# A change to a kernel

A Trainium2 kernel in raw Bass. Each change is traced through the code before it is run; then its result is given, and at the end why.

## The inputs

From the reference program:

~~~python
D_MODEL = 1024
BATCH = 1
SEQ = 256
DEPTH = 2
N_A_LAYERS = (DEPTH + 1) // 2
N_C_LAYERS = DEPTH // 2
D_FF = 4 * D_MODEL
EPS = 1e-6
NEG = -1e30
CONV_WIDTH = D_MODEL // 2
CONV_GROUPS = 8
CONV_K = 3
MLA_HEADS = 8
MLA_NOPE = 64
MLA_ROPE = 32
MLA_V = 64
MLA_KV_RANK = 256
MLA_Q_RANK = 3 * MLA_KV_RANK
ROPE_THETA = 10000.0
MLA_Q_BLOCK = 128
A_IN = 3 * CONV_WIDTH + MLA_Q_RANK + MLA_KV_RANK + MLA_ROPE
A_MIX = CONV_WIDTH + MLA_HEADS * MLA_V
NSA_HEADS = 16
NSA_GROUPS = 4
NSA_REP = NSA_HEADS // NSA_GROUPS
NSA_DH = 64
CMP_LEN = 32
CMP_STRIDE = 16
SLC_LEN = 64
N_SEL = 16
WINDOW = 512
NSA_Q_BLOCK = 32
FORCE_BONUS = 1e4
KV_W = NSA_GROUPS * NSA_DH
C_MIX = NSA_HEADS * NSA_DH
C_IN = C_MIX + 6 * KV_W + 3 * NSA_HEADS
CHUNK = 64
N_META = 16
PAD_FRONT = 128 - N_META
Q_BLOCK = 128
NORM_EPS = 1e-6
NEG_INF = -1e30
A_HEADS = 8
A_DIM = 64
IDX_HEADS = 8
IDX_DIM = 64
IDX_SCALE = (IDX_DIM ** -0.5) * (IDX_HEADS ** -0.5)
TOPK_MAX = 256
B_HEADS = 4
B_DK = 64
B_DV = 128
def setup_inputs(seed=0):
    out = dict(first_inputs(seed))
    for name, value in second_inputs(seed + 1).items():
        if name != "x":
            out[name + "_2"] = value
    return out
def setup_inputs(seed=0):
    import zlib
    import numpy as np
    out = dict(_drawn_inputs(seed))
    spreads = {}
    factors = {'a_q_norm': 6.515,
     'a_kv_norm': 4.178,
     'c_cmp_pe_k': 8.0,
     'rel_bias_2': 8.0,
     'norm_g_2': 3.895,
     'final_g_2': 2.878,
     'gla_gate_b_2': 5.421}
    for name, (base, spread) in spreads.items():
        noise = np.random.default_rng([zlib.crc32(name.encode()), seed]).standard_normal(out[name].shape)
        drawn = base * np.exp(spread * noise) if base else spread * noise
        out[name] = __import__('jax').numpy.asarray(drawn.astype(out[name].dtype))
    for name, factor in factors.items():
        out[name] = (out[name] * factor).astype(out[name].dtype)
    return out
~~~

## The kernel

This version passes the check below. Parts that the changes do not touch are left out, as marked.

~~~python
from collections import namedtuple
from contextlib import ExitStack
import numpy as np
import concourse.bass as bass
from concourse import mybir
F32 = mybir.dt.float32
F32R = mybir.dt.float32r
ALU = mybir.AluOpType
ACT = mybir.ActivationFunctionType
AX = mybir.AxisListType
P = 128
SEQ, D = 256, 1024
KD = D // P
# ... lines 14 to 18 left out
D_FF = 4 * D
FF_STEP = 4
FF_STEPS = D_FF // P // FF_STEP
MLA_H, MLA_NOPE, MLA_ROPE, MLA_QD = 8, 64, 32, 96
CONV_W = 512
Q_RANK, KV_RANK = 768, 256
NSA_H, NSA_G, NSA_R, DH = 16, 4, 4, 64
CMP_LEN, CMP_STRIDE = 32, 16
N_CMP = (SEQ - CMP_LEN) // CMP_STRIDE + 1
# ... lines 28 to 36 left out
CH_AT = [0] + [META + CHUNK * c for c in range(SEQ // CHUNK)]
CH_N = [META] + [CHUNK] * (SEQ // CHUNK)
# ... lines 39 to 44 left out
X1 = slice(META, TT)
CHUNK_TILES = 16
RING = 3
HALF = CHUNK_TILES // 2
SPLITS = 6
class Plan:
# ... lines 51 to 59 left out
    def count(self):
        halves = max(i for i, tile in enumerate(self.tiles) if tile is not None) // HALF + 1
        last = [max(i for i in range(HALF * h, HALF * h + HALF) if self.tiles[i] is not None) + 1
                for h in range(halves)]
        self.half_end = {n: h for h, n in enumerate(last)}
        self.done, parts = {}, 0
# ... lines 66 to 71 left out
        self.last = last
# ... lines 73 to 77 left out
def weight_plan():
# ... lines 79 to 87 left out
        for m, cols in enumerate(col_sets):
# ... lines 89 to 104 left out
    def mlp(layer):
# ... lines 106 to 109 left out
        def down(j):
# ... lines 111 to 137 left out
    kv = NSA_H * DH
# ... lines 139 to 144 left out
    for which in "kv":
# ... lines 146 to 186 left out
def pack_weights(inputs, tiles):
    out = np.zeros((len(tiles) // CHUNK_TILES, P, CHUNK_TILES, P), np.float32)
    for n, t in enumerate(tiles):
        if t is None:
# ... lines 191 to 197 stand in the diff
            place[:len(rows), :len(cols)] = inputs[name][lead][rows[0]:rows[-1] + 1][:, cols]
    return out.reshape(-1, P, CHUNK_TILES * P)
PARAMS = {}
def param_plan():
    at = 0
# ... lines 203 to 213 left out
        at, n = PARAMS[name]
# ... lines 215 to 231 left out
def constants():
# ... lines 233 to 239 left out
    half = MLA_ROPE // 2
# ... lines 241 to 247 left out
    src = i.copy()
# ... lines 249 to 308 left out
    at, places = 0, {}
# ... lines 310 to 316 left out
        at, n = places[name]
        out[:a.shape[0], at:at + n] = a
    return out
class Evacuations:
    def __init__(self):
        self.bank, self.done, self.before = {}, {}, {}
        self.n = {"dve": 0, "act": 0}
    def stage(self, banks, products):
        last = {}
        for i, (group, by, *place) in enumerate(products):
            b = place[0] if place else banks[i % len(banks)]
            self.n[by] += 1
            self.bank[group], self.done[group] = b, (by + "_evac", self.n[by])
            self.before[group] = last.get(b)
            last[b] = group
        return self
def evacuation_plan():
    def of(name, n, by):
        return [((name, i), by[i % len(by)]) for i in range(n)]
    dve, act = ["dve"], ["act"]
    e = Evacuations()
    def at(name, i, by, b):
        return (name, i), by, b
    e.stage((), [at("a_cq", i, "dve", i) for i in range(3)]
            + [at("a_ckv", 0, "dve", 3), at("a_kr", 0, "dve", 4), at("a_gc", 0, "dve", 5), at("a_gc", 1, "dve", 0),
               at("a_swap", 0, "dve", 1), at("a_u", 0, "dve", 2),
# ... lines 343 to 351 stand in the diff
    e.stage((2, 0, 4, 5, 3, 1, 6), of("b_small", 1, dve) + of("b_iq", 4, dve) + aq[0:2] + of("g_gate", 2, dve)
            + of("b_iw", 1, dve) + of("b_dist", 2, act) + aq[2:4] + of("g_q", 2, dve) + of("g_k", 2, dve) + of("g_v", 3, act)
            + [kd[0], att[0], kd[1], att[1], ak[0], kd[2], att[2], kd[3], att[3], att[4], ak[1]] + of("g_new", N_CH - 1, dve)
            + ak[2:4] + of("g_out", GLA_H, act) + of("b_av", 3, act) + of("g_norm", GLA_H, dve)
            + [(gate, "dve", (3, 5)[n % 2]) for n, gate in enumerate(gates)])
# ... lines 357 to 365 left out
SEMAPHORES = (
# ... lines 367 to 373 left out
    "post_squared post_paired post_summed post_root x_added "
    "inner_squared inner_summed inner_root inner_scaled inner_rounded inner_low "
    "unit_scored unit_biased unit_topped unit_exped unit_weighted unit_turned unit_copied unit_weighed "
# ... lines 377 to 383 stand in the diff
    "iw_turned silu_tanh d_scored d_biased d_topped d_exped d_weighted d_turned d_copied d_weighed "
# ... lines 385 to 392 left out
        self.plan, self.banks = plan, banks
# ... lines 394 to 396 left out
    def emptied(self, *group):
        name, value = self.banks.done[group]
        return self.all[name], value
class Tiles:
    def __init__(self, nc, ctx, n_c1, n_c2, places, places2):
        def sb(name, shape, where=ctx, dtype=F32):
            return where.enter_context(nc.sbuf_tensor(name, shape, dtype))
# ... lines 404 to 411 stand in the diff
        self.zero_one = sb("zero_one", [P, 2])
        self.xT = sb("residual", [P, KD, TT])
        self.h_high = sb("operand_high", [P, KD, TT], dtype=F32R)
        self.h_low = sb("operand_low", [P, KD, TT], dtype=F32R)
        self.sq = sb("squares", [P, KD, TT])
        self.mT = sb("branch_out", [P, KD, TT])
        self.cols = sb("norm_columns", [P, 8])
# ... lines 419 to 446 left out
                    self.c_zT = sb("c_z", [64, 2, NSA_G, SEQ], blocks)
                self.c_y_low = sb("c_y_low", [P, KD, SEQ], own, F32R)
                self.c_blk = sb("c_blocks", [P, 2, NSA_G, N_CMP, 16], own)
# ... lines 450 to 452 left out
                self.c_kcz = sb("c_kc", [P, 2, NSA_G, N_CMP], own)
                self.c_vcb = sb("c_vc", [P, NSA_G, NSA_R, DH], own)
                self.c_kz = sb("c_k", [P, 2, 2, NSA_G, SEQ], own)
                self.c_val = sb("c_v", [P, 2, 2 * NSA_G * DH], own)
                self.c_gates = sb("c_gates", [P, 2, 3 * NSA_H], own)
                self.c_qT = sb("c_q", [P, KD, SEQ], own)
# ... lines 459 to 522 left out
    def bank(self, b, n=1):
        return self.psum[:, 512 * b:512 * (b + n)]
    def const(self, name):
        at, n = self.places[name]
        return self.con[:, at:at + n]
    def const2(self, name):
        at, n = self.places2[name]
        return self.con2[:, at:at + n]
    def param(self, name):
        at, n = PARAMS[name]
        return self.par[:, at:at + n]
class Order:
    def __init__(self, engine, sem):
        self.engine, self.sem, self.n = engine, sem, 0
    def step(self, ins):
        ins.then_inc(self.sem, 1)
        self.n += 1
    def after(self):
        self.engine.wait_ge(self.sem, self.n)
RAWS, PROBS, TURNED = 2, 4, 2
COLS = [(0, P), (P, 3 * P)]
UC = K1 + K2 + META
A_UNITS, C_UNITS = MLA_H, 2 * NSA_H
# ... lines 546 to 555 left out
PARTS = ((0, 1), (2, 3), (4, 5), (6,), (7,))
PART_OF = {part[-1]: n for n, part in enumerate(PARTS)}
# ... lines 558 to 567 left out
def sync_program(nc, t, s, weights, out_d, n_chunks):
    sp = nc.sync
    arrived = (s.chunk_arrived_0, s.chunk_arrived_1, s.chunk_arrived_2)
    for c in range(n_chunks):
# ... lines 572 to 574 left out
        if c >= RING:
            sp.wait_ge(s.weights_split, 2 * (c - RING + 1))
# ... lines 577 to 581 left out
class WeightRounder:
    def __init__(self, nc, t, s, plan):
        self.nc, self.t, self.s, self.plan, self.n = nc, t, s, plan, 0
    def upto(self, halves):
        nc, t, s = self.nc, self.t, self.s
        arrived = (s.chunk_arrived_0, s.chunk_arrived_1, s.chunk_arrived_2)
        while self.n < min(halves, self.plan.halves):
            n, chunk = self.n, self.n // 2
            raw = t.ring[:, chunk % RING, (n % 2) * HALF * P:(n % 2 + 1) * HALF * P]
# ... lines 591 to 597 stand in the diff
    def beyond(self, group, n):
        self.upto(self.plan.consumed_by(self.plan.end[group] + n) + SPLITS)
def scalar_program(nc, t, sig, x_d, params_d, const_d, const2_d):
    act, s = nc.scalar, sig.s
    bank = t.bank
    weights = WeightRounder(nc, t, s, sig.plan)
    own = Order(act, s.act_order)
    evacuated = [0]
    def emptied(ins, *group):
        evacuated[0] += 1
        assert sig.banks.done[group] == ("act_evac", evacuated[0]), group
        ins.then_inc(s.act_evac, 1)
    def bank_of(*group):
        return bank(sig.banks.bank[group])
# ... lines 612 to 617 left out
        own.step(act.activation(tmp, sums, ACT.Ln, bias=t.zero_one[:, 1:2], scale=1.0 / width))
# ... lines 619 to 622 left out
    def pre_root(norm, toks):
        act.wait_ge(s.pre_summed, PRE[norm] + 1)
        w = toks.stop - toks.start
# ... lines 626 to 638 stand in the diff
    def post_root(norm):
        act.wait_ge(s.post_summed, POST[norm] + 1)
        root(bank(POST_BANK[norm])[:, 0:SEQ], D, t.sq[:, KD - 2, X1], t.sq[:, KD - 1, X1]).then_inc(s.post_root, 1)
    def x_added(norm):
        def ready(k):
            act.wait_ge(s.x_added, KD * POST[norm] + k + 1)
        return ready
    def room_beyond(group, per):
        return lambda k: weights.beyond(group, per * max(k - 2, 0))
# ... lines 648 to 655 left out
    def mlp(layer, gain, before, last):
        hidden, relu, high, _ = t.mlp[layer]
        base, norm = 2 * FF_STEPS * layer, "mlp" + str(layer)
        round_first(norm, gain, X1, x_added(before), room_beyond(last, FF_STEP))
        def up(j):
            half = j % 2
            for pair in range(2):
# ... lines 663 to 667 left out
                act.activation(hidden[:, half, mine, :], relu[:, half, mine, :], ACT.Square).then_inc(s.hidden_squared, 1)
                if j >= 2 and pair == 0:
                    act.wait_ge(*sig.product("down", layer, j - 2, KD - 1))
                act.wait_ge(s.hidden_squared, n)
                act.copy(high[:, half, mine, :], hidden[:, half, mine, :]).then_inc(s.hidden_rounded, 1)
# ... lines 673 to 677 left out
        for m in range(KD):
            if m < KD - 2:
                weights.behind("down", layer, FF_STEPS - 1, m)
            if m in PART_OF:
                act.wait_ge(*sig.product("down", layer, FF_STEPS - 1, m))
                post_square(PARTS[PART_OF[m]], bank(DOWN_BANKS[PART_OF[m]]))
        post_root(norm)
    def causal_units(first, units, bufs, head_out, between=None, turned_too=None):
        raw, prob, turned, stat = bufs
        for i in range(units + 4):
# ... lines 688 to 698 left out
            if 0 <= u < units:
# ... lines 700 to 704 left out
                act.copy(turned[:, u % TURNED, :], bank(2 + u % 2)[:, 0:3 * P]).then_inc(s.unit_copied, 1)
            if i >= 4:
                head_out(i - 4)
    def mixer_a():
        def ready(k):
            act.wait_ge(s.x_loaded_0 if k < 4 else s.x_loaded_1, 16)
        def room(k):
# ... lines 712 to 726 left out
        for k in range(KD):
            if k == 4:
                weights.behind("a_gc", 1)
            src = t.a_qn[:, k, :] if k < 6 else t.a_kvn[:, k - 6, :]
            act.wait_ge(s.inner_scaled, k + 1)
            act.copy(t.a_c_high[:, k, :], src).then_inc(s.inner_rounded, 1)
        act.wait_ge(s.a_k_roped, 1)
        act.copy(t.a_kT[64:96, 0:MLA_H // 2, :],
                 t.a_kr[64:96, None, :].to_broadcast([32, MLA_H // 2, SEQ])).then_inc(s.a_k_spread_act, 1)
# ... lines 736 to 746 left out
        def between(i):
            if 1 <= i <= A_WOVEN_TO:
                weights.beyond(("a_v",), A_WOVEN * i)
            if i in (7, 9):
                act.wait_ge(*sig.emptied("a_gb", (i - 7) // 2))
                for k in (i - 7, i - 6):
                    act.copy(t.a_c_high[:, k, :], t.a_yc[:, k, :]).then_inc(s.y_rounded, 1)
        def head_out(u):
            if u % 2:
                act.wait_ge(s.unit_weighed, u + 1)
                act.copy(t.a_c_high[:, 4 + u // 2, :], bank(4 + u // 2 % 2)[:, 0:SEQ]).then_inc(s.y_rounded, 1)
# ... lines 758 to 764 stand in the diff
        for i in range(2):
            emptied(act.activation(t.c_val[:, i, :], bank_of("c_v", i), ACT.Copy, scale=t.cols[:, i:i + 1]), "c_v", i)
        weights.behind("c_gates", 0)
        weights.behind("c_q", 0)
# ... lines 769 to 779 stand in the diff
            if i % 4 == 0 and 4 <= i <= 24:
# ... lines 781 to 786 stand in the diff
                act.activation(by_tile, by_tile, ACT.Exp).then_inc(s.c_cmp_exped, 1)
        def turned_too(u):
            g, tile = u // 8, u % 8 - CMP_UNIT
            if tile in (0, 1):
                act.copy(t.c_pct[:, g, tile, :], bank(2 + u % 2)[:, CMP_COLS:CMP_COLS + P]).then_inc(s.c_cmp_copied, 1)
        def head_out(u):
            if u % 4 == 3:
                act.wait_ge(s.unit_weighed, C_FIRST + u + 1)
                act.copy(t.c_y_high[:, u // 4, :], bank(4 + u // 4 % 2)[:, 0:SEQ]).then_inc(s.y_rounded, 1)
# ... lines 796 to 814 left out
    def mixer_ab():
        last = ("down", 1, FF_STEPS - 1, KD - 1)
        ready, room = x_added("mlp1"), room_beyond(last, 5)
# ... lines 818 to 826 left out
        for half in range(2):
# ... lines 828 to 908 left out
        for i in range(DSA_H + 5):
            if i in GATE_AT:
                n = GATE_AT.index(i)
                name, src, m = gates[n]
# ... lines 913 to 934 left out
    def mixer_cd():
        gain = t.param("norm_g")[:, 8:16]
# ... lines 937 to 980 left out
        def log1p(h):
            place = t.s_ab[:, h % 2, :]
# ... lines 983 to 989 left out
            act.activation(place, place, ACT.Ln, bias=t.ones[:, 0:1]).then_inc(s.s_log1p, 1)
# ... lines 991 to 993 left out
        def sigmoid(g):
            name, src, part = (("e_gc", t.e_gc), ("e_gd", t.e_gd))[g // 2] + (g % 2,)
            place = t.e_sig[:, 2 * g:2 * g + 2, :]
            act.wait_ge(*sig.emptied(name, part))
# ... lines 998 to 1001 left out
            act.activation(place, place, ACT.Exp, scale=-1.0).then_inc(s.silu_tanh, 1)
        def round_head(h):
            act.wait_ge(s.heads_gated, GLA_H + h + 1)
            act.copy(t.y_high[:, h, :], t.sq[:, h, X1]).then_inc(s.y_rounded, 1)
        def round_pair(p):
            act.wait_ge(s.y_ready, 4 + p + 1)
            act.copy(t.y_high[:, 4 + p, :], t.mT[:, 4 + p, X1]).then_inc(s.y_rounded, 1)
# ... lines 1009 to 1029 left out
        gain = t.param("final_g")
        for m in range(KD):
            weights.behind("out", 3, m)
            if m in PART_OF:
                part = slice(PARTS[PART_OF[m]][0], m + 1)
                act.wait_ge(s.sum_added, KD + PART_OF[m] + 1)
                act.activation(t.sq[:, part, X1], t.xT[:, part, X1], ACT.Square).then_inc(s.pre_squared, 1)
        for m in range(2):
            act.activation(t.xT[:, m, X1], t.xT[:, m, X1], ACT.Copy, scale=gain[:, m:m + 1]).then_inc(s.final_gained, 1)
        pre_root("final", X1)
        for m in range(2, KD):
            act.activation(t.xT[:, m, X1], t.xT[:, m, X1], ACT.Copy, scale=gain[:, m:m + 1]).then_inc(s.final_gained, 1)
# ... lines 1042 to 1055 left out
class WeightSplitter:
    def __init__(self, nc, t, s, plan):
        self.nc, self.t, self.s, self.plan, self.n = nc, t, s, plan, 0
    def upto(self, halves):
        nc, t, s = self.nc, self.t, self.s
        while self.n < min(halves, self.plan.halves):
# ... lines 1062 to 1074 stand in the diff
    weights = WeightSplitter(nc, t, s, sig.plan)
    own = Order(dve, s.dve_order)
    evacuated = [0]
    def emptied(ins, *group):
        evacuated[0] += 1
        assert sig.banks.done[group] == ("dve_evac", evacuated[0]), group
        ins.then_inc(s.dve_evac, 1)
    def bank_of(*group):
        return bank(sig.banks.bank[group])
# ... lines 1084 to 1094 left out
    def pre_pair(norm, k, toks):
        dve.wait_ge(s.pre_squared, 4 * PRE[norm] + k // 2 + 1)
        dve.tensor_tensor(t.sq[:, k, toks], t.sq[:, k, toks], t.sq[:, k + 1, toks], ALU.add).then_inc(s.pre_paired, 1)
# ... lines 1098 to 1101 left out
    def first_lows(norm, gain, toks, add, room=None):
# ... lines 1103 to 1122 left out
    def post_part(norm, n, b, gain):
        dve.wait_ge(s.post_squared, len(PARTS) * POST[norm] + n + 1)
        k = PARTS[n][0]
        if len(PARTS[n]) == 2:
            dve.tensor_tensor(t.sq[:, k, X1], t.sq[:, k, X1], t.sq[:, k + 1, X1], ALU.add).then_inc(s.post_paired, 1)
# ... lines 1128 to 1133 left out
    def add_x(k):
# ... lines 1135 to 1137 left out
        for i in (k, k + 1):
            dve.tensor_tensor(t.xT[:, i, X1], t.xT[:, i, X1], t.mT[:, i, X1], ALU.add).then_inc(s.x_added, 1)
# ... lines 1140 to 1149 left out
    def mlp(layer, gain_pre, gain, before, last):
        hidden, relu, high, low = t.mlp[layer]
        base, norm = 2 * FF_STEPS * layer, "mlp" + str(layer)
# ... lines 1153 to 1179 left out
    def causal_units(first, units, bufs, bias, slope, gate, low, between=None):
        raw, prob, turned, stat = bufs
# ... lines 1182 to 1205 left out
        for i in range(units + 4):
# ... lines 1207 to 1210 left out
            if gate is not None and 0 <= i - 2 < units:
                own.after()
                place = stat[:, (i - 2) % PROBS, 4:6]
# ... lines 1214 to 1225 left out
    def mixer_a():
        gain = t.param("norm_mix_pre")[:, 0:8]
        def room(k):
# ... lines 1229 to 1231 left out
        rstd, both = t.mT[:, 0, X1], t.mT[:, 2, X1]
# ... lines 1233 to 1261 left out
        for k in range(KD):
            gain = gains[0][:, k:k + 1] if k < 6 else gains[1][:, k - 6:k - 5]
# ... lines 1264 to 1276 left out
        dve.tensor_tensor(t.a_kr[R, :], t.a_kr[R, :], t.a_qT[R, 0, :], ALU.add).then_inc(s.a_k_roped, 1)
        dve.wait_ge(s.a_k_roped, 1)
        dve.tensor_copy(t.a_kT[R, MLA_H // 2:MLA_H, :],
                        t.a_kr[R, None, :].to_broadcast([32, MLA_H // 2, SEQ])).then_inc(s.a_k_spread_dve, 1)
# ... lines 1281 to 1288 left out
        def convolve(k, ms):
            for m in ms:
                src, w = t.a_conv[:, m, k:k + SEQ], cw[:, 4 * k + m:4 * k + m + 1]
# ... lines 1292 to 1310 left out
        def rope(pair):
# ... lines 1312 to 1317 left out
            dve.tensor_tensor(q, q, t.a_rope[R, heads, :], ALU.add).then_inc(s.a_q_roped, 1)
        def keys(g):
            dve.wait_ge(*sig.product("a_k", g))
            heads = t.a_kT[0:64, 4 * g:4 * g + 4, :].rearrange("p (m h) t -> p m h t", h=2)
            dve.tensor_copy(heads[:, :, 0, :], pairs(bank_of("a_k", g)[0:64]))
            emptied(dve.tensor_copy(heads[:, :, 1, :], pairs(bank_of("a_k", g)[64:128])), "a_k", g)
# ... lines 1324 to 1355 left out
        def low_of(n, k, src):
            dve.wait_ge(s.y_rounded, n)
            dve.tensor_tensor(t.a_c_low[:, k, :], src, t.a_c_high[:, k, :].bitcast(F32), ALU.subtract).then_inc(s.y_low, 1)
# ... lines 1359 to 1362 left out
        out_project("a", 0, t.param("norm_mix_post")[:, 0:8])
    def mixer_c():
# ... lines 1365 to 1386 stand in the diff
                to = [t.c_kz[64 * half:64 * half + 64, g, half].rearrange("p (m h) t -> p m h t", h=2)[:, :, odd, :] for half in range(2)]
# ... lines 1388 to 1394 stand in the diff
        emptied(dve.tensor_tensor(t.mT[0:48, 2, X1], bank_of("c_gates", 0)[0:48, 0:SEQ], t.mT[0:48, 0, X1], ALU.mult), "c_gates", 0)
        weights.behind("c_gates", 0)
        def queries(m):
            dve.wait_ge(*sig.product("c_q", m))
            emptied(dve.scalar_tensor_tensor(t.c_qT[:, m, :], bank_of("c_q", m)[:, 0:SEQ], DH ** -0.5,
# ... lines 1400 to 1409 stand in the diff
        own.step(dve.tensor_scalar(t.c_gel[:], t.c_gel[:], 0.044715, 1.0, ALU.mult, ALU.add))
        own.after()
        dve.tensor_tensor(t.c_gel[:], t.c_gel[:], t.c_hid[:], ALU.mult).then_inc(s.c_gelu_in, 1)
        dve.wait_ge(*sig.emptied("c_gates_turned", 0))
        own.step(dve.tensor_scalar(t.c_gates[:], t.c_gates[:], 0.5, 0.5, ALU.mult, ALU.add))
# ... lines 1415 to 1418 left out
        dve.wait_ge(s.c_gelu_out, 1)
        own.step(dve.scalar_tensor_tensor(t.c_gel[:], t.c_gel[:], 1.0, t.c_hid[:], ALU.add, ALU.mult))
        own.after()
        own.step(dve.tensor_scalar(t.c_gel[:], t.c_gel[:], 0.5, None, ALU.mult))
        own.after()
# ... lines 1424 to 1429 stand in the diff
            src = bank_of("c_kc", 0)[0:64, 0:60].rearrange("p (g n) -> p g n", g=NSA_G)
            dve.tensor_copy(t.c_kcz[0:64, 0], src)
            emptied(dve.tensor_copy(t.c_kcz[64:128, 1], src), "c_kc", 0)
            for r in range(NSA_R):
                rows = slice(CMP_PAD * r, CMP_PAD * r + CMP_PAD)
                ins = dve.tensor_copy(t.c_vcb[rows, :, r, :], bank_of("c_vc", 0)[rows, 64:64 + NSA_G * DH].rearrange("p (g d) -> p g d", g=NSA_G))
            emptied(ins, "c_vc", 0)
# ... lines 1437 to 1440 left out
        def cmp_scores(g):
            by_tile, by_head, tops, spread_tops = of_group(g)
            n = NSA_R * N_CMP
            dve.wait_ge(s.c_cmp_scored, g + 1)
# ... lines 1445 to 1449 left out
            dve.tensor_tensor(by_head, by_head, spread_tops, ALU.subtract).then_inc(s.c_cmp_topped, 1)
        def cmp_weights(g):
            _, by_head, tops, spread_tops = of_group(g)
            dve.wait_ge(s.c_cmp_exped, g + 1)
# ... lines 1454 to 1459 left out
            dve.tensor_tensor(t.c_pc[:, g, :, :, 0:N_CMP].rearrange("p t h n -> p (t h) n"), by_head, spread_tops,
# ... lines 1461 to 1468 stand in the diff
                weights.beyond(("c_q", KD - 1), HALF)
            if g < NSA_G and at == CMP_UNIT:
                cmp_scores(g)
            if g < NSA_G and at == CMP_UNIT + 1:
                cmp_weights(g)
        def low(u):
            if u % 4 == 3:
# ... lines 1476 to 1481 stand in the diff
    def head_scale(kind, first, h, toks, tmp):
# ... lines 1483 to 1490 left out
    def add_out(dst, src):
        dve.tensor_tensor(dst, src, dst, ALU.add).then_inc(s.sum_added, 1)
    def mixer_ab():
        dve.wait_ge(s.constants_2_loaded, 16)
        gain, rstd = t.param("norm_g")[:, 0:8], t.mT[:, 0, T2]
# ... lines 1496 to 1510 left out
        def keys(m):
            dve.wait_ge(*sig.product("b_ak", m))
            dve.tensor_tensor(t.b_akz[0:64, 2 * m, :], bank_of("b_ak", m)[0:64, 0:TT], rstd[0:64], ALU.mult)
            emptied(dve.tensor_tensor(t.b_akz[64:128, 2 * m + 1, :], bank_of("b_ak", m)[64:128, 0:TT], rstd[64:128], ALU.mult), "b_ak", m)
        spans_ = ((0, K1), (K1, K1 + K2))
        def add_scores(h):
            dve.wait_ge(s.idx_relued, h + 1)
            for tile, (c0, c1) in enumerate(spans_):
                relu, weight, place = t.b_relu[:, h % 2, c0:c1], t.b_iw[:, tile, h:h + 1], t.b_work[:, c0:c1]
# ... lines 1520 to 1526 left out
        def select(n):
            for _ in range(n):
# ... lines 1529 to 1531 left out
                place = t.b_work[:, c0:c1]
# ... lines 1533 to 1540 left out
                if i == TOP_ROUNDS - 1:
                    own.after()
                    dve.tensor_scalar(t.b_sel[:, c0:c1], place, TAKEN / 2, NEG, ALU.is_ge, ALU.mult).then_inc(s.b_selected, 1)
# ... lines 1544 to 1575 left out
        for place in (t.g_e2, t.g_e3):
# ... lines 1577 to 1617 left out
        for c in range(N_CH - 1):
# ... lines 1619 to 1621 left out
            last = CH_AT[c] + CH_N[c] - 1
# ... lines 1623 to 1662 left out
        def biased(h):
            scores, raw = bank(h % 2), t.d_raw[:, h % 2, :]
# ... lines 1665 to 1723 left out
    def mixer_cd():
        gain, rstd = t.param("norm_g")[:, 8:16], t.mT[:, 0, X1]
# ... lines 1726 to 1756 left out
        def both(table, toks):
# ... lines 1758 to 1762 left out
        for half in range(2):
# ... lines 1764 to 1778 left out
        def keys(m):
            dve.wait_ge(*sig.product("e_dk", m))
            emptied(dve.tensor_tensor(t.e_dk[:, m, :], bank_of("e_dk", m)[:, 0:TT], t.mT[:, 0, T2], ALU.mult), "e_dk", m)
# ... lines 1782 to 1813 left out
        def masked(h):
# ... lines 1815 to 1817 left out
            dve.tensor_tensor(t.s_z[:, h % 2, :], bank(h % 2)[:, 0:CD_N], t.const2("strict_bias"), ALU.add).then_inc(s.s_masked, 1)
        def softplus(h):
# ... lines 1820 to 1822 left out
            dve.scalar_tensor_tensor(t.s_lg[:, h % 2, :], t.s_z[:, h % 2, :], 0.0, t.s_ab[:, h % 2, :], ALU.max, ALU.add).then_inc(s.s_logged, 1)
        def added(h):
# ... lines 1825 to 1827 left out
            dve.tensor_tensor(t.s_wt[:, h % 2, :], bank(2 + h % 2)[:, 0:CD_N], t.s_z[:, h % 2, :], ALU.add).then_inc(s.s_added, 1)
        def gate_product(g):
            name, gate, part = (("e_gc", t.e_gc), ("e_gd", t.e_gd))[g // 2] + (g % 2,)
            dve.wait_ge(*sig.product(name, part))
            emptied(scaled(gate[:, 2 * part:2 * part + 2, :], pairs(bank_of(name, part)), slice(0, P), 2), name, part)
        def gated(g):
            gate, part = (t.e_gc, t.e_gd)[g // 2], slice(2 * (g % 2), 2 * (g % 2) + 2)
# ... lines 1835 to 1843 left out
        def low(k, src):
            dve.wait_ge(s.y_rounded, 24 + k + 1)
            dve.tensor_tensor(t.y_low[:, k, :], src, t.y_high[:, k, :].bitcast(F32), ALU.subtract).then_inc(s.y_low, 1)
# ... lines 1847 to 1881 left out
        for m in range(KD):
# ... lines 1883 to 1888 left out
            if m < KD - 2:
                dve.wait_ge(s.pre_squared, 4 * PRE["final"] + n + 1)
                dve.tensor_tensor(t.sq[:, m - 1, X1], t.sq[:, m - 1, X1], t.sq[:, m, X1], ALU.add).then_inc(s.pre_paired, 1)
# ... lines 1892 to 1905 left out
class WeightReader:
    def __init__(self, nc, t, s, plan):
        self.nc, self.t, self.s, self.plan = nc, t, s, plan
        self.at, self.have = 0, 0
    def take(self, n=1):
        while self.plan.tiles[self.at] is None:
            self.at += 1
        half, k = divmod(self.at, HALF)
        assert k + n <= HALF
        if half >= self.have:
            self.nc.tensor.wait_ge(self.s.weights_split, half + 1)
# ... lines 1917 to 1923 stand in the diff
        if self.at in self.plan.half_end:
# ... lines 1925 to 1927 left out
def tensor_program(nc, t, sig):
    pe, s, plan = nc.tensor, sig.s, sig.plan
    bank = t.bank
    w = WeightReader(nc, t, s, plan)
    def matmul(out, lhs, rhs, start, stop):
        return pe.matmul(out, lhs, rhs, start=start, stop=stop, skip_group_check=True)
# ... lines 1934 to 1941 left out
        before = sig.banks.before[group]
        if before is not None:
            pe.wait_ge(*sig.emptied(*before))
    def wait_emptied(name, n):
        for i in range(n):
            pe.wait_ge(*sig.emptied(name, i))
# ... lines 1948 to 1963 left out
    def project(name, n_tiles, xs, width, before=None):
# ... lines 1965 to 1977 left out
    def project_tokens(name, xs, firsts, n_cols, before=None):
# ... lines 1979 to 1990 left out
    def pre_stats(norm, k, toks):
        pe.wait_ge(s.pre_paired, 4 * PRE[norm] + k // 2 + 1)
        ins = matmul(bank(PRE_BANK[norm])[:, 0:toks.stop - toks.start], t.ones[:, :], t.sq[:, k, toks], k == 0, k == KD - 2)
        if k == KD - 2:
            ins.then_inc(s.pre_summed, 1)
    def first_ready(norm, toks, stats):
        def ready(k):
            for pair, at in enumerate(stats):
                if at == k:
                    pre_stats(norm, 2 * pair, toks)
            pe.wait_ge(s.first_low, KD * PRE[norm] + k + 1)
        return ready
# ... lines 2003 to 2007 left out
        ins = matmul(bank(POST_BANK[norm])[:, 0:SEQ], t.ones[:, :], t.sq[:, m, X1], m == 0, m == KD - 1)
# ... lines 2009 to 2024 left out
    def mlp(layer):
        norm = "mlp" + str(layer)
# ... lines 2027 to 2042 left out
        def down(j):
# ... lines 2044 to 2064 left out
    def causal_units(first, units, queries, keys, values, out_of, between=None, scored_too=None, turned_too=None):
# ... lines 2066 to 2100 left out
    def mixer_a():
        hk = operand(range(KD), X1)
# ... lines 2103 to 2143 left out
        def keys(g):
            wait_free("a_k", g)
            for i in range(2):
                product(bank(sig.banks.bank["a_k", g])[:, SEQ * i:SEQ * i + SEQ], inner[6:8], ("a_k", g) if i else ())
# ... lines 2148 to 2189 left out
        end_branch("a")
    def mixer_c():
# ... lines 2192 to 2199 stand in the diff
        wait_free("c_q", 0)
        product(bank(sig.banks.bank["c_q", 0])[:, 0:SEQ], hk, ("c_q", 0))
        wait_free("c_gates_turned", 0)
        pe.wait_ge(*sig.emptied("c_gates", 0))
        for i in range(2):
# ... lines 2205 to 2226 stand in the diff
            pe.wait_ge(s.columns_copied, MIX["c"] + 1)
            pe.matmul(bank(7)[0:64, 0:60], t.param("w2_k")[0:64], t.c_gel[:, 0, :], start=True, stop=True).then_inc(s.c_projected, 1)
            for g in range(NSA_G):
                ins = pe.matmul(bank(7)[:, 64 + DH * g:64 + DH * g + DH], t.c_hv4[:, g].rearrange("p r n -> p (r n)"),
                                t.param("w2_v")[0:64], start=True, stop=True)
# ... lines 2232 to 2244 stand in the diff
                    first = CMP_COLS + NSA_R * N_CMP * tile + 2 * N_CMP * (j % 2)
                    ins = pe.matmul(bank(u % 2)[:, first:first + 2 * N_CMP], t.c_qT[:, j, P * tile:P * tile + P], t.c_kcz[:, :, g, :],
                                    start=True, stop=True)
            ins.then_inc(s.c_cmp_scored, 1)
# ... lines 2249 to 2251 left out
                pe.wait_ge(s.c_cmp_weighted, g + 1)
                pe.transpose(bank(2 + u % 2)[:, CMP_COLS:CMP_COLS + P], t.c_pc[:, g, tile].rearrange("p h n -> p (h n)"), t.ident[:, :])
# ... lines 2254 to 2259 stand in the diff
        ys = [(t.c_y_high[:, k, :], t.c_y_low[:, k, :]) for k in range(KD)]
        def out_part(k):
            if k == 0:
                pe.wait_ge(*sig.emptied("c_q", KD - 2))
            pe.wait_ge(s.y_low, 8 + k + 1)
            for m in range(2):
                ins = multiply(bank(6)[:, SEQ * m:SEQ * m + SEQ], w.take(), ys[k], k == 0 and m == 0, k == KD - 1)
                w.finished(ins, *(("out", 1, m) if k == KD - 1 else ()))
# ... lines 2268 to 2275 stand in the diff
            j = u // 4
            out = bank(4 + j % 2)
# ... lines 2278 to 2284 left out
            odd = (u // 2) % 2
            return out[64 * odd:64 * odd + 64, 0:SEQ], u % 2 == 0, u % 4 == 3
# ... lines 2287 to 2292 stand in the diff
            if k == KD - 1:
                pe.wait_ge(s.y_low, 16)
# ... lines 2295 to 2351 left out
    def mixer_ab():
        hk = operand(range(KD), T2)
# ... lines 2354 to 2358 left out
        def unit(name, m, before=None):
# ... lines 2360 to 2381 left out
        for half in range(2):
# ... lines 2383 to 2495 left out
    def mixer_cd():
        hk, hq = operand(range(KD), T2), operand(range(KD), X1)
# ... lines 2498 to 2592 left out
        def weigh(h):
# ... lines 2594 to 2597 left out
            cd_weighted(bank(b)[64 * (h % 2):64 * (h % 2) + 64, cols], t.e_dv, t.s_wt[:, h % 2, :], slice(64 * h, 64 * h + 64)).then_inc(s.s_weighed, 1)
# ... lines 2599 to 2635 left out
def gpsimd_program(nc, t, sig, by_distance_d):
# ... lines 2637 to 2648 left out
        pool.wait_ge(s.a_convolved, m + 1)
        pool.tensor_tensor(t.a_yc[:, m, :], t.a_yc[:, m, :], t.mT[:, 0, X1], ALU.mult).then_inc(s.a_conv_scaled, 1)
# ... lines 2651 to 2656 stand in the diff
    pool.wait_ge(*sig.emptied("b_dist", 1))
    pool.dma_start(by_distance_d, t.b_gb[0:DSA_H, 0:2, :].rearrange("p a n -> p (a n)")).then_inc(s.distance_written, 16)
# ... lines 2659 to 2665 left out
    for place in (t.e_dqz, t.r_qz):
        pool.memset(place[:], 0.0).then_inc(s.cd_zeroed, 1)
# ... lines 2668 to 2670 left out
        sig = Signals(nc, ctx, plan, evacuation_plan())
# ... lines 2672 to 2692 left out
        "weights": pack_weights(a, plan.tiles),
# ... lines 2694 to 2705 left out
~~~

## The check

Each version is built for the chip and then run in the instruction-level simulator with its race detector on. The run must end, and the outputs must be finite and agree with the reference within bounds. A version can fail by a data race, a semaphore race, a deadlock, NaN or inf, wrong values, a read of memory that it has not written, or a refusal by the build. The simulator fills memory that was never written with NaN and refuses most reads of bytes that still belong to an earlier tile. The race detector takes semaphore waits and drains, with what follows from them, as order. Queue order serves between TensorE's matmuls and transposes, except in the row-tile case below; on another engine it does not order a compute instruction's write after an earlier compute instruction's read, whatever the distance. It also counts as data races, when nothing orders them, two engines on one PSUM bank and 32-partition quadrant, reads included; two matmuls from different row tiles of one tiling mode into one bank and quadrant; and two Pool instructions in which different Q7 cores both read or both write the same 16 partitions, the cores being counted from each operand's start partition. A wait on an engine's compute instruction covers its earlier compute instructions. Most reads of SBUF or PSUM bytes last written under another tensor's name are refused, padding included.

## Change 1, to the kernel above

~~~diff
--- before.py
+++ after.py
@@ -191,7 +191,7 @@
             continue
         place = out[n // CHUNK_TILES, :, n % CHUNK_TILES]
         if t[0] == "cmp_w1":
-            w = inputs["c_cmp_w1_" + t[1]][0].reshape(2, 16, DH, DH).transpose(0, 2, 1, 3).reshape(P, 16 * DH)
+            w = inputs["c_cmp_w1_" + t[1]][0].reshape(2, 16, DH, DH).transpose(0, 2, 3, 1).reshape(P, 16 * DH)
             place[:, :] = w[:, P * t[2]:P * t[2] + P]
         else:
             name, lead, rows, cols = t
@@ -343,9 +343,9 @@
                at("a_q", 0, "dve", 3), at("a_q", 1, "act", 4), at("a_rope", 0, "dve", 0), at("a_q", 2, "dve", 5), at("a_rope", 1, "dve", 1),
                at("a_q", 3, "act", 7), at("a_rope", 2, "dve", 2), at("a_k", 0, "dve", 4), at("a_rope", 3, "dve", 3), at("a_k", 1, "dve", 5),
                at("a_v", 0, "act", 6), at("a_v", 1, "act", 7), at("a_u", 1, "dve", 6), at("a_gb", 0, "dve", 7), at("a_gb", 1, "dve", 6)])
-    e.stage((2, 0, 4, 5, 3, 1), of("c_z", 2, dve) + of("c_k", 2, dve) + of("c_v", 2, act)
-            + [(("c_gates", 0), "dve", 6), (("c_q", 0), "dve", 2), (("c_hid", 0), "dve", 4), (("c_hid", 1), "dve", 5),
-               (("c_gates_turned", 0), "act", 6), (("c_q", 1), "dve", 3), (("c_kc", 0), "dve", 7), (("c_vc", 0), "dve", 7)]
+    e.stage((), [at("c_z", 0, "dve", 2), at("c_z", 1, "dve", 0), at("c_k", 0, "dve", 4), at("c_v", 0, "act", 3), at("c_v", 1, "act", 1),
+                 at("c_gates", 0, "dve", 6), at("c_q", 0, "dve", 2), at("c_k", 1, "dve", 5), at("c_hid", 0, "dve", 0), at("c_hid", 1, "dve", 1),
+                 at("c_gates_turned", 0, "act", 6), at("c_q", 1, "dve", 3), at("c_kc", 0, "dve", 7), at("c_vc", 0, "dve", 7)]
             + [(("c_q", m), "dve", 6 + m % 2) for m in range(2, KD)])
     aq, ak, kd, att = of("b_aq", 4, dve), of("b_ak", 4, dve), of("g_kd", N_CH - 1, act), of("g_att", N_CH, dve)
     gates = [(name, m) for name in ("b_gb", "b_ga") for m in range(4)]
@@ -377,7 +377,7 @@
     "y_ready y_rounded y_low y_low_pool "
     "up_relued hidden_squared hidden_rounded hidden_split banks_zeroed "
     "a_padded a_zeroed a_convolved a_conv_scaled a_k_roped a_k_spread_act a_k_spread_dve a_q_roped "
-    "c_zeroed c_blocks c_gates_turned c_gelu_in c_gelu_out c_hid_out c_projected c_cmp_scored c_cmp_topped c_cmp_exped "
+    "c_zeroed c_blocks c_blocks_v c_gates_turned c_gelu_in c_gelu_out c_hid_out c_projected c_cmp_scored c_cmp_topped c_cmp_exped "
     "c_cmp_weighted c_cmp_turned c_cmp_copied "
     "b_zeroed idx_scored idx_relued idx_added b_selected g_zeroed g_gated g_logged g_differed g_exped "
     "lin_turned lin_scored lin_new lin_out norm_squared norm_summed norm_root norm_mean "
@@ -404,8 +404,7 @@
         self.places, self.places2 = places, places2
         self.psum = ctx.enter_context(nc.psum_tensor("psum", [P, 8 * 512], F32))
         self.ring = sb("weight_ring", [P, RING, CHUNK_TILES * P])
-        self.w_high = sb("weights_high", [P, SPLITS, HALF * P], dtype=F32R)
-        self.w_low = sb("weights_low", [P, SPLITS, HALF * P], dtype=F32R)
+        self.w_split = sb("weights_split", [P, SPLITS, 2, HALF * P], dtype=F32R)
         self.par = sb("params", [P, N_PARAM])
         self.ident = sb("identity", [P, P])
         self.ones = sb("ones", [P, P])
@@ -591,7 +590,7 @@
             nc.scalar.wait_ge(arrived[chunk % RING], 16 * (chunk // RING + 1))
             if n >= SPLITS:
                 nc.scalar.wait_ge(s.half_done, n - SPLITS + 1)
-            nc.scalar.copy(t.w_high[:, n % SPLITS, :], raw).then_inc(s.weights_rounded, 1)
+            nc.scalar.copy(t.w_split[:, n % SPLITS, 0, :], raw).then_inc(s.weights_rounded, 1)
             self.n += 1
     def behind(self, *group):
         self.upto(self.plan.consumed[group] + SPLITS)
@@ -626,13 +625,15 @@
         root(bank(PRE_BANK[norm])[:, 0:w], D, t.mT[:, 0, toks], t.mT[:, 1, toks]).then_inc(s.pre_root, 1)
     def wait_columns(norm):
         act.wait_ge(s.columns_copied, MIX[norm] + 1)
-    def round_first(norm, gain, toks, ready, room):
+    def round_first(norm, gain, toks, ready, room, ahead=None):
         for k in range(0, KD, 2):
             for i in (k, k + 1):
                 ready(i)
                 act.activation(t.h_high[:, i, toks], t.xT[:, i, toks], ACT.Copy, scale=gain[:, i:i + 1]).then_inc(s.first_rounded, 1)
             pre_square(k, toks)
             room(k)
+        if ahead is not None:
+            ahead()
         pre_root(norm, toks)
     def post_square(part, b):
         act.activation(t.sq[:, part[0]:part[-1] + 1, X1], pairs(b, len(part)), ACT.Square).then_inc(s.post_squared, 1)
@@ -758,7 +759,9 @@
         causal_units(0, A_UNITS, t.a_units, head_out, between)
         out_project("a", 0)
     def mixer_c():
-        round_first("c", t.param("norm_mix_pre")[:, 8:16], X1, x_added("mlp0"), room_beyond(("down", 0, FF_STEPS - 1, KD - 1), 8))
+        round_first("c", t.param("norm_mix_pre")[:, 8:16], X1, x_added("mlp0"), room_beyond(("down", 0, FF_STEPS - 1, KD - 1), 8),
+                    lambda: weights.beyond(("down", 0, FF_STEPS - 1, KD - 1), 8 * (KD - 1)))
+        act.preload_act_table_set("exp_and_others")
         weights.behind("c_zk")
         wait_product("c_v")
         wait_columns("c")
@@ -769,11 +772,10 @@
         act.wait_ge(s.c_gates_turned, 1)
         emptied(act.activation(t.c_gates[:, :, :], bank_of("c_gates_turned", 0)[:, 0:96].rearrange("p (i n) -> p i n", i=2),
                                ACT.Tanh, scale=0.5), "c_gates_turned", 0)
-        for which in "kv":
-            weights.behind("c_hid", which)
+        weights.behind("c_hid", "k")
         act.wait_ge(s.c_gelu_in, 1)
         act.activation(t.c_gel[:], t.c_gel[:], ACT.Tanh, scale=float(np.sqrt(2.0 / np.pi))).then_inc(s.c_gelu_out, 1)
-        act.preload_act_table_set("natural_log_exp_and_others")
+        weights.behind("c_hid", "v")
         weights.behind("c_q", 1)
         def between(i):
             g, at = divmod(i, 8)
@@ -781,6 +783,8 @@
                 weights.behind("c_q", i // 4 + 1)
             if i == 30:
                 weights.beyond(("c_q", KD - 1), HALF)
+            if i == C_UNITS:
+                act.preload_act_table_set("natural_log_exp_and_others")
             if g < NSA_G and at == CMP_UNIT + 1:
                 act.wait_ge(s.c_cmp_topped, g + 1)
                 by_tile = t.c_cs[:, g].rearrange("p t h n -> p (t h n)")
@@ -1062,13 +1066,17 @@
             n = self.n
             raw = t.ring[:, n // 2 % RING, (n % 2) * HALF * P:(n % 2 + 1) * HALF * P]
             nc.vector.wait_ge(s.weights_rounded, n + 1)
-            nc.vector.tensor_tensor(t.w_low[:, n % SPLITS, :], raw, t.w_high[:, n % SPLITS, :].bitcast(F32),
+            nc.vector.tensor_tensor(t.w_split[:, n % SPLITS, 1, :], raw, t.w_split[:, n % SPLITS, 0, :].bitcast(F32),
                                     ALU.subtract).then_inc(s.weights_split, 1)
             self.n += 1
     def behind(self, *group):
         self.upto(self.plan.consumed[group] + SPLITS)
     def beyond(self, group, n):
         self.upto(self.plan.consumed_by(self.plan.end[group] + n) + SPLITS)
+def blocks(engine, t, j, half):
+    src = t.c_zT[:, j, :, 16 * half:16 * half + 16 * N_CMP].rearrange("p g (n l) -> p g n l", l=16)
+    place = t.param(("pe_k", "pe_v")[j])[0:64, None, None, 16 * half:16 * half + 16].to_broadcast([64, NSA_G, N_CMP, 16])
+    return engine.tensor_tensor(t.c_blk[64 * half:64 * half + 64, j], src, place, ALU.add)
 def vector_program(nc, t, sig):
     dve, s = nc.vector, sig.s
     bank = t.bank
@@ -1365,22 +1373,19 @@
         gain = t.param("norm_mix_pre")[:, 8:16]
         first_lows("c", gain, X1, add_x)
         last = ("down", 0, FF_STEPS - 1, KD - 1)
-        weights.beyond(last, 8 * (KD - 4))
+        weights.beyond(last, 8 * (KD - 1))
         pre_newton("c", X1)
         dve.wait_ge(*sig.product("c_zk"))
         for g in range(2):
             view, dst = pairs(bank_of("c_z", g)), t.c_zT[:, g].rearrange("p (m h) t -> p m h t", h=2)
             scaled(dst[:, :, 0, :], view[0:64], slice(0, 64), 2)
             emptied(scaled(dst[:, :, 1, :], view[64:128], slice(64, 128), 2), "c_z", g)
-        weights.beyond(last, 8 * (KD - 1))
-        dve.wait_ge(*sig.emptied("c_z", 1))
-        for j, emb in enumerate(("pe_k", "pe_v")):
-            for half in range(2):
-                src = t.c_zT[:, j, :, 16 * half:16 * half + 16 * N_CMP].rearrange("p g (n l) -> p g n l", l=16)
-                place = t.param(emb)[0:64, None, None, 16 * half:16 * half + 16].to_broadcast([64, NSA_G, N_CMP, 16])
-                dve.tensor_tensor(t.c_blk[64 * half:64 * half + 64, j], src, place, ALU.add).then_inc(s.c_blocks, 1)
+        weights.behind("c_zk")
+        dve.wait_ge(*sig.emptied("c_z", 0))
+        for half in range(2):
+            blocks(dve, t, 0, half).then_inc(s.c_blocks, 1)
         dve.wait_ge(s.c_zeroed, 5)
-        for g in range(2):
+        def keys(g):
             view = pairs(bank_of("c_k", g))
             for odd in range(2):
                 rows = slice(64 * odd, 64 * odd + 64)
@@ -1388,7 +1393,7 @@
                 scaled(to[0], view[rows], rows, 2)
                 ins = scaled(to[1], view[rows], rows, 2)
             emptied(ins, "c_k", g)
-        weights.behind("c_zk")
+        keys(0)
         copy_columns("c", ((0, P), (1, P)))
         weights.behind("c_v")
         dve.wait_ge(*sig.product("c_gates", 0))
@@ -1400,10 +1405,15 @@
                                              t.mT[:, 0, X1], ALU.mult, ALU.mult), "c_q", m)
             weights.behind("c_q", m)
         queries(0)
+        keys(1)
         for j, which in enumerate("kv"):
             dve.wait_ge(*sig.product("c_hid", which))
-            emptied(dve.tensor_copy(t.c_hid[:, j, :], bank_of("c_hid", j)[0:64, 0:NSA_G * N_CMP]), "c_hid", j)
-            weights.behind("c_hid", which)
+            hidden, cols = bank_of("c_hid", j), slice(0, NSA_G * N_CMP)
+            own.step(dve.tensor_copy(t.c_hid[:, j, :], hidden[64:128, cols]))
+            own.after()
+            emptied(dve.tensor_tensor(t.c_hid[:, j, :], hidden[0:64, cols], t.c_hid[:, j, :], ALU.add), "c_hid", j)
+            if j == 0:
+                weights.behind("c_hid", which)
         dve.wait_ge(*sig.emptied("c_hid", 1))
         own.step(dve.tensor_tensor(t.c_gel[:], t.c_hid[:], t.c_hid[:], ALU.mult))
         own.after()
@@ -1424,6 +1434,7 @@
         dve.tensor_copy(t.c_hv4[:, :, :, 0:N_CMP],
                         t.c_gel[:, 1, :].rearrange("p (g n) -> p g n", g=NSA_G)[:, :, None, :]
                         .to_broadcast([64, NSA_G, NSA_R, N_CMP])).then_inc(s.c_hid_out, 1)
+        weights.behind("c_hid", "v")
         queries(1)
         def compressed():
             dve.wait_ge(s.c_projected, 2)
@@ -1461,8 +1472,6 @@
                               ALU.mult).then_inc(s.c_cmp_weighted, 1)
         def between(i):
             g, at = divmod(i, 8)
-            if i == 1:
-                compressed()
             if i % 4 == 0 and 4 <= i <= 24:
                 queries(i // 4 + 1)
             if i == 30:
@@ -1476,6 +1485,7 @@
                 dve.wait_ge(s.y_rounded, 8 + u // 4 + 1)
                 dve.tensor_tensor(t.c_y_low[:, u // 4, :], bank(4 + u // 4 % 2)[:, 0:SEQ], t.c_y_high[:, u // 4, :].bitcast(F32),
                                   ALU.subtract).then_inc(s.y_low, 1)
+        compressed()
         causal_units(C_FIRST, C_UNITS, t.c_units, t.const("distance"), lambda u: SLOPES[u // 2],
                      lambda u: t.c_gates[:, :, NSA_H * (1 + u % 2) + u // 2], low, between)
         out_project("c", 1, t.param("norm_mix_post")[:, 8:16])
@@ -1917,7 +1927,13 @@
             self.have = half + 1
         self.at += n
         cols = slice(k * P, (k + n) * P)
-        return self.t.w_high[:, half % SPLITS, cols], self.t.w_low[:, half % SPLITS, cols]
+        both = self.t.w_split[:, half % SPLITS, :, cols]
+        return both[:, 0, :], both[:, 1, :]
+    def take_both(self, n):
+        self.take(n)
+        half, k = divmod(self.at - n, HALF)
+        assert (k, n) == (0, HALF)
+        return self.t.w_split[:, half % SPLITS].rearrange("p i n -> p (i n)")
     def finished(self, ins, *group):
         if group:
             assert self.plan.end[group] == self.at, group
@@ -2192,8 +2208,7 @@
         hk = operand(range(KD), X1)
         places = [(name, g) for name in ("c_z", "c_k") for g in range(2)]
         products_together(("c_zk",), [(bank(sig.banks.bank[place])[:, m * SEQ:(m + 1) * SEQ], m == 0) for place in places for m in range(2)],
-                          hk, first_ready("c", X1, (3, 5, 7)))
-        pre_stats("c", KD - 2, X1)
+                          hk, first_ready("c", X1, (3, 5, 7, 7)))
         project_tokens("c_v", hk, (0, P), 512)
         turn_columns("c", ((0, META, P), (1, META + P, P)))
         project("c_gates", 1, hk, SEQ)
@@ -2205,22 +2220,19 @@
             ins = pe.matmul(bank(sig.banks.bank["c_gates_turned", 0])[:, 48 * i:48 * i + 48], t.mT[0:48, 2, META + P * i:META + P * i + P],
                             t.ident[0:48, 0:48], start=True, stop=True)
         ins.then_inc(s.c_gates_turned, 1)
-        pe.wait_ge(s.c_blocks, 4)
         for j, which in enumerate("kv"):
             wait_free("c_hid", j)
-            parts = w.take(8)
+            for half in range(2):
+                pe.wait_ge((s.c_blocks, s.c_blocks_v)[j], half + 1)
+            both = w.take_both(8)
             for l in range(16):
-                for part in parts:
-                    ins = pe.matmul(bank(sig.banks.bank["c_hid", j])[0:64, 0:NSA_G * N_CMP], part[:, DH * l:DH * l + DH].bitcast(F32),
-                                    t.c_blk[:, j, :, :, l].rearrange("p g n -> p (g n)"),
-                                    start=l == 0 and part is parts[0], stop=l == 15 and part is parts[1])
+                ins = pe.matmul(bank(sig.banks.bank["c_hid", j])[:, 0:NSA_G * N_CMP], both[:, l:2 * HALF * P:16].bitcast(F32),
+                                t.c_blk[:, j, :, :, l].rearrange("p g n -> p (g n)"), start=l == 0, stop=l == 15)
             w.finished(ins, "c_hid", which)
         wait_free("c_q", 1)
         product(bank(sig.banks.bank["c_q", 1])[:, 0:SEQ], hk, ("c_q", 1))
-        wait_emptied("c_k", 2)
         wait_emptied("c_v", 2)
         wait_emptied("c_hid", 2)
-        wait_emptied("c_q", 2)
         def compress():
             wait_free("c_kc", 0)
             pe.wait_ge(s.c_hid_out, 1)
@@ -2232,13 +2244,15 @@
             ins.then_inc(s.c_projected, 1)
         def scored_too(u):
             g, at = divmod(u, 8)
+            if u == 0:
+                wait_emptied("c_k", 2)
+                wait_emptied("c_q", 1)
             if at == CMP_UNIT + 2:
                 pe.wait_ge(s.c_cmp_topped, g + 1)
             if at != CMP_UNIT:
                 return
             if g == 0:
                 pe.wait_ge(*sig.emptied("c_kc", 0))
-                pe.wait_ge(*sig.emptied("c_vc", 0))
             pe.wait_ge(*sig.emptied("c_q", 2 * g + 1))
             for tile in range(2):
                 for j in (2 * g, 2 * g + 1):
@@ -2254,6 +2268,8 @@
         def query_part(m, k):
             if k == 0:
                 wait_free("c_q", m)
+                if m == 3:
+                    pe.wait_ge(*sig.emptied("c_vc", 0))
             for x in (k, k + 1):
                 ins = multiply(bank(6 + m % 2)[:, 0:SEQ], w.take(), hk[x], x == 0, x == KD - 1)
                 w.finished(ins, *(("c_q", m) if x == KD - 1 else ()))
@@ -2268,8 +2284,6 @@
         def between(i):
             if i < 24:
                 query_part(2 + i // 4, 2 * (i % 4))
-            if i == 1:
-                compress()
             if i in C_OUT_AT:
                 out_part(C_OUT_AT[i])
         def out_of(u):
@@ -2287,6 +2301,7 @@
         def values(u):
             c = NSA_G * DH * (u % 2) + DH * (u // 2 // NSA_R)
             return t.c_val[:, 0, c:c + DH], t.c_val[:, 1, c:c + DH]
+        compress()
         causal_units(C_FIRST, C_UNITS, lambda u: t.c_qT[:, u // 4, :], lambda u: t.c_kz[:, u % 2, (u // 2) % 2, u // 2 // NSA_R, :],
                      values, out_of, between, scored_too, turned_too)
         def last_rows(k):
@@ -2651,6 +2666,11 @@
     pool.wait_ge(s.x_added, KD * POST["mlp0"] + 1)
     for place in (t.c_kcz, t.c_kz, t.c_vcb, t.c_hv4, t.c_pc):
         pool.memset(place[:], 0.0).then_inc(s.c_zeroed, 1)
+    pool.wait_ge(s.c_zeroed, 5)
+    pool.wait_ge(*sig.emptied("c_z", 1))
+    blocks(pool, t, 1, 0).then_inc(s.c_blocks_v, 1)
+    pool.wait_ge(s.c_blocks_v, 1)
+    blocks(pool, t, 1, 1).then_inc(s.c_blocks_v, 1)
     pool.wait_ge(s.x_added, KD * POST["mlp1"] + 1)
     for place in (t.b_ikz, t.b_akz):
         pool.memset(place[:], 0.0).then_inc(s.b_zeroed, 1)
~~~

### Trace

1. Hunks in order.
- `pack_weights`: column order of `cmp_w1` changes from (l, out) to (out, l).
- Evacuation plan: banks are given by hand; `c_hid` moves from 4/5 to 0/1, and `c_k` 1 comes after `c_q` 0.
- Semaphore `c_blocks_v` is added.
- `w_high` and `w_low` become `w_split` [P, 6, 2, 1024], the same bytes.
- ACT: `ahead` in `round_first`; table preloads move; `behind("c_hid","v")` moves past the Tanh.
- DVE: only j=0 blocks, `keys(1)` later, `c_hid` summed from two partition halves, `compressed()` moved before the units.
- PE: fourth pre-stat inside `first_ready`, `take_both`, one matmul per l, `compress()` moved, waits moved.
- Pool: j=1 blocks in two instructions.

2. Does the new weight layout give the same product? Row is half*64+d, column is out*16+l. Eight tiles fill 1024 columns. `"p i n -> p (i n)"` puts element (i, out, l) at i*1024+out*16+l = 16*(64i+out)+l. `both[:, l:2*HALF*P:16]` has stop 2048, so l=0 and l=15 both give 128 columns: outs of the high part, then of the low. The output is therefore high in PSUM rows 0–63 and low in 64–127. `start=l == 0, stop=l == 15` makes one group of 16. DVE copies rows 64–127 to `c_hid`, passes `own.after()`, then adds rows 0–63: one PSUM input and one SBUF input, which is legal. Values agree with the old sum.

3. `take_both` asserts (k, n) == (0, HALF). `take(8)` already requires k+8 <= 8, so k is 0, and `self.at - n` is the start even after skipped tiles. The bitcast keeps 4 bytes. TensorE reads a step of 16 elements along the partition, with partitions from dim 0 alone.

4. Do evacuation counts match? DVE code order: c_z0, c_z1, c_k0, c_gates, c_q0, c_k1, c_hid0, c_hid1, c_q1, c_kc, c_vc, c_q2 onward. The plan's dve entries run the same. ACT: c_v0, c_v1, c_gates_turned, again the same. Both `assert` lines hold.

5. Bank reuse. c_hid0 in bank 0 has `before` c_z1; c_hid1 in bank 1 has c_v1 (ACT); c_q0 in 2 has c_z0; c_q1 in 3 has c_v0; c_q3 in 7 has c_vc. `wait_free` covers each. Unit scores use banks 0/1, turned ones 2/3, outputs 4/5. Before the units PE has `wait_emptied("c_hid", 2)`; on DVE's counter that lies after c_k1 and c_q0, so banks 0, 1, 2, 4, 5 and `c_kz` are settled whether `scored_too` runs before or after the scores.

6. The wait on c_q1 was dropped (`wait_emptied("c_q", 1)`). Bank 3 is next written by the turn of unit 1, and `c_qT[:, 1]` is read at u=2 by the compressed scores, behind their own wait on c_q 1, and by the unit scores from u=4. DVE runs `queries(1)`, `compressed()`, then the units; a turn needs DVE's weighted probabilities for that unit, which come after c_q1's evacuation. Scores of u=4 reuse bank 0, which needs DVE to have finished u=2. The printed unit body is cut, but that dependence is inherent in the data flow.

7. Dropped c_vc wait in `scored_too`. `c_vcb` is used only after `c_cmp_weighted` for the group, a DVE signal later than `compressed()`. Bank 7 for c_q3 waits for c_vc twice. Inside `compressed()`, `c_projected` 2 means both bank 7 groups ended before DVE reads. No collision there.

8. Could the earlier `compress()` deadlock? PE: c_hid k, c_hid v, c_q1, waits, compress (needs `c_hid_out`). DVE: c_hid sums, gelu, `c_hid_out`, `behind("c_hid","v")`, `queries(1)`, `compressed()`. ACT: `behind("c_hid","k")`, Tanh, `behind("c_hid","v")`. DVE's gelu waits on ACT's Tanh, which needs only c_hid k done. Weights of c_hid v and c_q1 are already split under `behind("c_q", 0)`, six halves ahead of c_q0. No cycle.

9. The `ahead` call: ACT rounds to half base+13, whose last index base+12 needs `half_done` base+7, so PE through k=6. Those steps need `first_low` 7 and pairs 0 and 1, which come from roundings and squares already issued. DVE's matching `beyond(last, 56)` follows `first_lows` and splits half by half, so k=5 and 6 are fed. At k=7 stats run for pair 2, then pair 3 with argument 6 == KD-2, which increments `pre_summed`. `pre_root` then proceeds; no circle.

10. Pool blocks. `emptied("c_z", 1)` covers both `c_zT` writes by DVE. Operands are SBUF only. The output of the half-1 block starts at partition 64, so Q7 cores 0–3 write rows 64–127, which the memsets gave to cores 4–7. The Trainium skill's GPSIMD page says consecutive Pool instructions are no barrier between cores. `pool.wait_ge(s.c_zeroed, 5)` closes this toward the memsets; both blocks read from start partition 0 with the same cores, and a wait on `c_blocks_v` 1 sits between. The later memset waits on `x_added` of mlp1, which follows the c_hid v product and hence `c_blocks_v` 2.

11. `c_zT` lies in the scope `blocks`, so its bytes may return, most plausibly as `c_y_low` (both 8192 bytes per partition). Is Pool's later read still ahead of that? PE's c_hid v waits `c_blocks_v` 2, DVE waits that product, and `c_y_low` is written after it. If another tensor such as `c_val` overlapped it instead, ACT's write would not be ordered; some of the allocation lines are left out.

12. DVE's j=0 blocks wait on c_z0, increment `c_blocks` to 2, and PE waits 1 then 2. The Pool bytes `c_blk[:, 1]` are disjoint. Semaphores have a single source each.

13. Tables: the Trainium skill lists exp and tanh in `exp_and_others`, with cheap functions in every set; the Ln set is reloaded at i = 32, inside the `units + 4` = 36 trips, before the final root.

14. No fault is found. The riskiest new access is Pool's read of `c_zT` and write of `c_blk` rows 64–127, closed by the `c_zeroed`, `c_z` and `c_blocks_v` waits; the remaining doubt is the unseen overlap of `c_zT`. A pass is expected.

Verdict before the run: it passes the check (chance of passing: 77 in 100).

### Result

The version passed the check. It also gave the right result on a Trainium2 chip.

## Why change 1 passed

A near version failed with a data race:

~~~text
RaceCondition: Serialization hazard (Pool instruction with Q7 core 4 writing SBUF partitions 64-79 then Pool instruction with Q7 core 0 writing SBUF partitions 64-79): the earlier instruction is Pool instruction #19 and engine Pool is only synchronized with Pool instructions through #14 when the current instruction issues; two Q7 cores both reading, or both writing, the same 16 SBUF partitions at the same time can corrupt data and hang the Pool engine (seen on trn2 hardware). Make the Pool engine wait for the earlier instruction's completion before it issues the current one.
Earlier instruction:
[cut]
~~~

From that version to this one:

~~~diff
--- before.py
+++ after.py
@@ -2667,7 +2667,9 @@
     for place in (t.c_kcz, t.c_kz, t.c_vcb, t.c_hv4, t.c_pc):
         pool.memset(place[:], 0.0).then_inc(s.c_zeroed, 1)
+    pool.wait_ge(s.c_zeroed, 5)
     pool.wait_ge(*sig.emptied("c_z", 1))
-    for half in range(2):
-        blocks(pool, t, 1, half).then_inc(s.c_blocks_v, 1)
+    blocks(pool, t, 1, 0).then_inc(s.c_blocks_v, 1)
+    pool.wait_ge(s.c_blocks_v, 1)
+    blocks(pool, t, 1, 1).then_inc(s.c_blocks_v, 1)
     pool.wait_ge(s.x_added, KD * POST["mlp1"] + 1)
     for place in (t.b_ikz, t.b_akz):
~~~

The place most likely to break is the Pool block. `blocks(pool, t, 1, 1)` reads `c_zT` from partition 0 and writes `c_blk[64:128, 1]`. Cores are counted from each operand's start partition, so core 0 writes partitions 64-79. Pool's memsets over 128-partition tensors have core 4 on those same partitions. Both write, and Pool's queue does not hold one instruction back for another core's share of an earlier one.

`pool.wait_ge(s.c_zeroed, 5)` makes all five memsets complete before either block is issued. `pool.wait_ge(s.c_blocks_v, 1)` completes the first block before the second.

The near version has neither line. Its message names core 4 writing partitions 64-79, then core 0 writing 64-79, with Pool known complete only through #14 while the earlier instruction is #19. The earlier one is likely a memset of this group and the later one the half-1 block; the message is cut before it names them. The wait on `c_z` 1 waits on a DVE counter and did not order them. The deciding rule, two cores on the same 16 partitions, is stated by the message; the GPSIMD page supports it by saying consecutive Pool instructions are no barrier between cores.

The trace in hindsight. The forecast was right. Step 10 decided it: it placed cores 0–3 on rows the memsets gave to cores 4–7 and closed that with the `c_zeroed` wait, which the near version lacks.

Step 8 is false in "which needs only c_hid k done": the Tanh waits for `c_gelu_in`, which DVE sends after both `c_hid` sums, so it needs the c_hid v product too. Only the `weights.behind("c_hid", "k")` before it stops at c_hid k; no cycle follows, since the printed waits of the c_hid v product do not need the Tanh.

In step 9, that k=5 is the first step to need this splitting rests on left-out lines; the conclusion that no circle forms stands.

Step 6 rested on a left-out unit body, step 8 partly on unseen plan lines, and step 11 on a guess about what reuses the `c_zT` bytes. The pass settles these for the simulator: no race, deadlock or stale read arose there. The chip run also gave the right result.

To carry over. When a Pool instruction writes or reads at a start partition other than 0, count the Q7 cores from each operand's start and check for a completion wait against earlier Pool instructions whose other cores likewise write, or likewise read, the same 16 partitions.
